# A change to a kernel

A Trainium2 kernel in Tile for eight cores. Each change is traced through the code before it is run; then its result is given, and at the end why.

## The inputs

From the reference program:

~~~python
D_MODEL = 1024
BATCH = 1
SEQ = 256
DEPTH = 2
CHUNK = 64
D_MIX = D_MODEL
N_SUB = 3
EPS = 1e-6
D_FF = ((8 * D_MODEL // 3 + 127) // 128) * 128
M_HEADS = 4
M_DQK = D_MODEL // 16
M_DV = D_MODEL // 8
M_WIDTH = M_HEADS * M_DV
GATE_CAP = 15.0
CONV_WIDTH = D_MODEL // 4
CONV_K = 3
A_HEADS = 4
A_KV_HEADS = 2
A_GROUP = A_HEADS // A_KV_HEADS
A_DH = D_MODEL // 16
A_WIDTH = A_HEADS * A_DH
WINDOW = 128
WIN_CHUNKS = WINDOW // CHUNK
N_BUCKETS = 32
MAX_DISTANCE = 128
SPLIT_SIZES = (M_HEADS * M_DQK, M_HEADS * M_DQK, M_WIDTH, M_HEADS, M_HEADS, M_WIDTH,
               CONV_WIDTH, CONV_WIDTH, CONV_WIDTH,
               A_HEADS * A_DH, A_KV_HEADS * A_DH, A_KV_HEADS * A_DH)
P_IN = sum(SPLIT_SIZES)
kernel_name = 'hybrid_mlstm_conv_swa_block'
_drawn_inputs = setup_float32
def setup_float32(seed: int = 0) -> dict:
    key = jax.random.key(0)
    ks = jax.random.split(key, 18)
    f32 = jnp.float32
    D = D_MODEL
    def nrm(k, shape, scale):
        return jax.random.normal(k, shape, f32) * scale
    return {
        'x': nrm(ks[0], (BATCH, SEQ, D), 1.0),
        'c': nrm(ks[1], (BATCH, D), 1.0),
        'ada_w': nrm(ks[2], (DEPTH, D, N_SUB * 3 * D), 0.5 * D ** -0.5),
        'ada_b': nrm(ks[3], (DEPTH, N_SUB * 3 * D), 0.01),
        'norm_pre': 1.0 + nrm(ks[4], (DEPTH, N_SUB, D), 0.05),
        'norm_post': 1.0 + nrm(ks[5], (DEPTH, N_SUB, D), 0.05),
        'ffn_w_gate': nrm(ks[6], (DEPTH, 2, D, D_FF), D ** -0.5),
        'ffn_w_up': nrm(ks[7], (DEPTH, 2, D, D_FF), D ** -0.5),
        'ffn_w_down': nrm(ks[8], (DEPTH, 2, D_FF, D), D_FF ** -0.5),
        'w_in': nrm(ks[9], (DEPTH, D, P_IN), D ** -0.5),
        'mlstm_igate_bias': nrm(ks[10], (DEPTH, M_HEADS), 0.1),
        'mlstm_fgate_bias': jnp.linspace(3.0, 6.0, M_HEADS, dtype=f32)[None, :]
                            + nrm(ks[11], (DEPTH, M_HEADS), 0.1),
        'mlstm_head_norm': 1.0 + nrm(ks[12], (DEPTH, M_WIDTH), 0.05),
        'conv_w': nrm(ks[13], (DEPTH, CONV_K, CONV_WIDTH), CONV_K ** -0.5),
        'attn_sinks': nrm(ks[14], (DEPTH, A_HEADS), 0.5),
        'rel_bias_table': nrm(ks[15], (N_BUCKETS, A_HEADS), 0.5),
        'w_out': nrm(ks[16], (DEPTH, D_MIX, D), D_MIX ** -0.5),
    }
def setup_float32(seed=0):
    import zlib
    import numpy as np
    out = dict(_drawn_inputs(seed))
    spreads = {}
    factors = {'mlstm_igate_bias': 64.0, 'attn_sinks': 8.0}
    for name, (base, spread) in spreads.items():
        noise = np.random.default_rng([zlib.crc32(name.encode()), seed]).standard_normal(out[name].shape)
        drawn = base * np.exp(spread * noise) if base else spread * noise
        out[name] = jnp.asarray(drawn.astype(out[name].dtype))
    for name, factor in factors.items():
        out[name] = (out[name] * factor).astype(out[name].dtype)
    return out
def setup_inputs():
    return {k: jnp.asarray(v).astype(jnp.bfloat16) for k, v in setup_float32(0).items()}
~~~

## The kernel

This version passes the check below.

~~~python
import ml_dtypes
import numpy as np
import concourse.bass as bass
from concourse import mybir
BF = mybir.dt.bfloat16
F32 = mybir.dt.float32
I32 = mybir.dt.int32
A = mybir.AluOpType
AF = mybir.ActivationFunctionType
AX = mybir.AxisListType
RG = [list(range(8))]
EPS = 1e-6
NB = 2
T = 128
DFF = 2816
FS = DFF // 8
FBLK = [(0, 128), (128, 128), (256, 96)]
MAGIC = float(0x5F3759DF)
def input_shard_spec():
    c = ("core_a", "core_b", "hbm")
    return {
        "ffn_w_gate": (None, None, None, c),
        "ffn_w_up": (None, None, None, c),
        "ffn_w_down": (None, None, c, None),
        "w_out": (None, c, None),
    }
def _bucket(rel):
    n = np.abs(rel)
    large = 8 + (np.log(np.maximum(n, 1) / 8) / np.log(128 / 8) * 8).astype(np.int32)
    large = np.minimum(large, 15)
    return (rel > 0).astype(np.int32) * 16 + np.where(n < 8, n, large)
def _consts():
    ident = np.eye(128, dtype=np.float32)
    s = np.arange(128)
    tri = np.where(s[:, None] > s[None, :], 1e30, 0.0).astype(np.float32)
    i = np.arange(128)[:, None]
    j = np.arange(256)[None, :]
    kc, qc = j // 64 - 2, i // 64
    amask = np.where((kc == qc) | (kc == qc - 1), 0.0, -1e30).astype(np.float32)
    rel = np.arange(384) - 255
    oh = (np.arange(32)[:, None] == _bucket(rel)[None, :]).astype(np.float32)
    return ident, tri, amask, oh
def kernel(tc, ins, outs):
    nc = tc.nc
    V, S, PE, SP, G = nc.vector, nc.scalar, nc.tensor, nc.sync, nc.gpsimd
    out = outs[0]
    pid = nc.partition_id()
    own = bass.ds(pid * 128, 128)
    from contextlib import ExitStack
    with ExitStack() as es:
        cst = es.enter_context(tc.sbuf_pool(name="cst", bufs=1))
        wk = es.enter_context(tc.sbuf_pool(name="wk", bufs=2))
        psp = es.enter_context(tc.psum_pool(name="psp", bufs=1))
        drp = nc.dram_tensor("bias_scratch", [2, 128, 384], BF)
        ET = mybir.EngineType
        es.enter_context(tc.manual_schedule(engines={ET.PE, ET.Activation, ET.DVE, ET.SP, ET.Pool}))
        def bank(tag, bufs, dt=F32):
            return psp.tile([128, 512 if dt == F32 else 1024], dt, name="ps_" + tag, tag=tag, bufs=bufs)
        def pa():
            return bank("A", 3)
        def pb():
            return bank("B", 2)
        def py_():
            return bank("Y", 2)
        c_id, c_tri, c_am, c_oh = _consts()
        kcst = cst.tile([128, 512], BF, name="kcst")
        ident, trim, am = kcst[:, 0:128], kcst[:, 128:256], kcst[:, 256:512]
        ohb = cst.tile([32, 384], BF, name="ohb")
        ones = cst.tile([128, 128], BF, name="ones")
        o1024 = cst.tile([128, 128], BF, name="o1024")
        o128 = cst.tile([128, 128], BF, name="o128")
        onesf = cst.tile([128, 128], F32, name="onesf")
        kc = cst.tile([128, 2], F32, name="kc")
        S.preload_act_table_set("natural_log_exp_and_others")
        V.memset(kc[:, 0:1], EPS)
        V.memset(kc[:, 1:2], 15.0)
        def after(i, *deps):
            for d in deps:
                tc.add_manual_dep(
                    i.ins, d.ins.name,
                    mybir.DependencyInfo(mybir.DependencyClass.Sync, mybir.DependencyReason.DATA),
                    reason="order",
                )
        chain = []
        def load(out, in_):
            d = SP.dma_start(out=out, in_=in_)
            chain.append(d)
            if len(chain) > 6:
                after(d, chain[-4 if len(chain) < 24 else -3])
        c8 = cst.tile([8, 128], BF, name="c8")
        k_cst = np.concatenate([c_id, c_tri, c_am], axis=1).astype(ml_dtypes.bfloat16)
        xs = cst.tile([32, 1024], BF, name="xs")
        vr0 = cst.tile([96, 128], BF, name="vr0")
        vr1 = cst.tile([72, 128], BF, name="vr1")
        vr2 = cst.tile([72, 128], BF, name="vr2")
        adw = [cst.tile([128, 3, 8, 384], BF, name=f"adw{l}") for l in range(2)]
        def load_ada(l, i):
            src = ins["ada_w"][l].rearrange("(k p) f -> p k f", p=128)
            for hk in range(2):
                k = slice(hk * 4, hk * 4 + 4)
                load(adw[l][:, i, k], src[:, k, bass.ds(pid * 384 + i * 3072, 384)])
        wg, wu, wd = [], [], []
        for s in range(4):
            wg.append(cst.tile([128, 8, FS], BF, name=f"wg{s}"))
            wu.append(cst.tile([128, 8, FS], BF, name=f"wu{s}"))
            wd.append(cst.tile([128, 3, 1024], BF, name=f"wd{s}"))
        def load_ffn(s):
            l, i = divmod(s, 2)
            for hk in range(2):
                for w, n in ((wg, "ffn_w_gate"), (wu, "ffn_w_up")):
                    k = slice(hk * 4, hk * 4 + 4)
                    load(w[s][:, k], ins[n][l, i].rearrange("(k p) f -> p k f", p=128)[:, k])
            load(wd[s][:, 0:2], ins["ffn_w_down"][l, i, 0:256].rearrange("(k p) f -> p k f", p=128))
            load(wd[s][0:96, 2], ins["ffn_w_down"][l, i, 256:352])
        win = [cst.tile([128, 8, 384], BF, name=f"win{l}") for l in range(2)]
        w8 = [cst.tile([128, 8, 8], BF, name=f"w8{l}") for l in range(2)]
        wo = [cst.tile([128, 1024], BF, name=f"wo{l}") for l in range(2)]
        for l in range(2):
            G.memset(win[l][:, :, 192:256], 0.0)
            G.memset(win[l][:, :, 320:384], 0.0)
        def load_win(l):
            src = ins["w_in"][l].rearrange("(k p) f -> p k f", p=128)
            load(w8[l][:], src[:, :, 1024:1032])
            load(wo[l][:], ins["w_out"][l])
            prev = []
            def ld(c0, n, off):
                if c0 == 0:
                    prev[:] = chain[-3:-1]
                d = SP.dma_start(out=win[l][:, :, c0:c0 + n], in_=src[:, :, bass.ds(off, n)])
                after(d, prev[-2])
                prev.append(d)
            with tc.If(pid < 4) as c1:
                ld(0, 64, pid * 64)
                ld(64, 64, pid * 64 + 256)
                ld(128, 128, pid * 128 + 1032)
                ld(256, 128, pid * 128 + 512)
            with c1.Else():
                with tc.If(pid < 6) as c2:
                    ld(0, 128, pid * 128 + (1544 - 512))
                    ld(128, 128, pid * 128 + (1800 - 512))
                    ld(256, 128, pid * 128 + (2056 - 512))
                with c2.Else():
                    ld(0, 128, pid * 128 + (2312 - 768))
                    ld(128, 64, pid * 64 + (2568 - 384))
                    ld(256, 64, pid * 64 + (2696 - 384))
        SP.dma_start(out=c8[:], in_=ins["c"].rearrange("a (k p) -> (a k) p", p=128))
        S.dma_start(out=kcst[:], in_=nc.inline_tensor(k_cst, name="k_cst")[:, :])
        load_ada(0, 0)
        for b in range(NB):
            S.dma_start(out=xs[b * 16:b * 16 + 16], in_=ins["x"][0, bass.ds(pid * 16 + b * 128, 16)])
        S.dma_start(out=vr1[0:72], in_=ins["ada_b"][0].rearrange("(k p) -> k p", p=128))
        S.dma_start(out=vr0[0:48], in_=ins["norm_pre"].rearrange("l s (k p) -> (l s k) p", p=128))
        S.dma_start(out=vr0[48:96], in_=ins["norm_post"].rearrange("l s (k p) -> (l s k) p", p=128))
        gs_b = cst.tile([128, 3, 8], BF, name="gs_b")
        gb = cst.tile([128, 2, 2], F32, name="gb")
        sk = cst.tile([128, 2, 2], F32, name="sk")
        nsk = cst.tile([128, 2, 2], F32, name="nsk")
        tb_ = cst.tile([32, 4], BF, name="tb_")
        h4 = pid % 4
        g2 = pid % 2
        load_ffn(0)
        SP.dma_start(out=tb_[:], in_=ins["rel_bias_table"][:, :])
        SP.dma_start(out=ohb[:], in_=nc.inline_tensor(c_oh.astype(ml_dtypes.bfloat16), name="k_oh")[:, :])
        for j, n in enumerate(("mlstm_igate_bias", "mlstm_fgate_bias", "attn_sinks")):
            SP.dma_start(out=gs_b[:, j], in_=ins[n].rearrange("l h -> (l h)").unsqueeze(0).to_broadcast([128, 8]))
        vr3 = cst.tile([8, 128], BF, name="vr3")
        SP.dma_start(out=vr3[0:2], in_=ins["mlstm_head_norm"][:, bass.ds((pid % 4) * 128, 128)])
        SP.dma_start(out=vr3[2:8], in_=ins["conv_w"].rearrange("l k f -> (l k) f")[:, bass.ds((pid % 2) * 128, 128)])
        def loads1():
            load_ada(0, 1)
            load_win(0)
        def loads2():
            load_ada(0, 2)
            bias_back()
            load_ffn(1)
        def loads3():
            SP.dma_start(out=vr2[:], in_=ins["ada_b"][1].rearrange("(k p) -> k p", p=128))
            load_ada(1, 0)
            load_ffn(2)
            load_ada(1, 1)
            load_win(1)
            load_ada(1, 2)
            load_ffn(3)
        V.memset(ones[:], 1.0)
        V.memset(o1024[:], 1.0 / 1024)
        V.memset(o128[:], 1.0 / 128)
        V.memset(onesf[:], 1.0)
        def sigmoid(o, x, scale=-1.0):
            S.activation(o, x, AF.Exp, scale=scale)
            S.activation(o, o, AF.Ln, bias=1.0)
            S.activation(o, o, AF.Exp, scale=-1.0)
        cT = cst.tile([128, 8], BF, name="cT")
        pt = bank("T", 1, BF)
        PE.transpose(pt[:, 0:8], c8[:], ident[0:8, 0:8])
        cf = wk.tile([128, 2, 8], F32, name="cf")
        V.tensor_scalar(cf[:, 0], pt[:, 0:8], -80.0, None, op0=A.max)
        sigmoid(cf[:, 1], cf[:, 0])
        V.tensor_tensor(cT[:], pt[:, 0:8], cf[:, 1], op=A.mult)
        vc0 = cst.tile([128, 96], F32, name="vc0")
        vc1 = cst.tile([128, 72], F32, name="vc1")
        vc3 = cst.tile([128, 8], F32, name="vc3")
        vc2 = cst.tile([128, 72], F32, name="vc2")
        def vtrans(vc, vr, n):
            p = bank("T", 1, BF)
            PE.transpose(p[:, 0:n], vr[0:n], ident[0:n, 0:n])
            V.tensor_copy(vc[:, 0:n], p[:, 0:n])
        av = cst.tile([128, 6, 8], F32, name="av")
        bv = cst.tile([128, 6, 8], F32, name="bv")
        cv = cst.tile([128, 6, 8], F32, name="cv")
        def exchange(*xs_):
            outs_ = [x[0] for x in xs_]
            with tc.collective(replica_groups=RG, shared_outs=outs_, sems=len(xs_)) as cc:
                incs = []
                for (dst, src, kind), r in zip(xs_, cc.sems):
                    pat = {"repeat": "R p f -> S p R f"} if kind == "ag" else {"rearrange": "R p S f -> S p R f"}
                    incs.append(cc.remote_dma_broadcast_einops(dst, src, remote_sem=r, **pat))
                for (dst, src, kind), r, inc in zip(xs_, cc.sems, incs):
                    cc.wait_inc(r, inc, acquire=[dst])
        msg = {}
        def mods_mm(s):
            l, i = divmod(s, 3)
            pm = bank("T", 1)
            for q in range(3):
                for k in range(8):
                    PE.matmul(pm[:, q:q + 1], lhsT=adw[l][:, i, k, q * 128:q * 128 + 128], rhs=cT[:, k:k + 1], start=k == 0, stop=k == 7)
            ms = wk.tile([128, 3], F32, name="ms")
            V.tensor_copy(ms[:], pm[:, 0:3])
            mg = wk.tile([128, 8, 3], F32, name="mg")
            msg[s] = mg
            return (mg[:], ms[:], "ag")
        def mods_post(s):
            l, i = divmod(s, 3)
            vb = (vc1, vc2)[l]
            mm = wk.tile([128, 8, 3], F32, name="mm")
            V.tensor_tensor(mm[:], msg[s][:], vb[:, 24 * i:24 * i + 24].rearrange("p (r f) -> p r f", f=3), op=A.add)
            m = mm[:].rearrange("p r f -> p (r f)")
            V.scalar_tensor_tensor(av[:, s], m[:, 8:16], 1.0, vc0[:, 8 * s:8 * s + 8], op0=A.add, op1=A.mult)
            V.tensor_copy(bv[:, s], m[:, 0:8])
            V.scalar_tensor_tensor(cv[:, s], m[:, 16:24], 1.0, vc0[:, 48 + 8 * s:56 + 8 * s], op0=A.add, op1=A.mult)
        xT = [cst.tile([128, 8, 16], F32, name=f"xT{b}") for b in range(NB)]
        hsh = [None] * NB
        def bk(v):
            return v.unsqueeze(2).to_broadcast([128, 8, 16])
        def tk(v):
            return v.unsqueeze(1).to_broadcast([128, 8, 16])
        def sqr(src, nm):
            sq = wk.tile([128, 8, 16], BF, name="sq" + nm)
            S.activation(sq[:], src, AF.Square)
            return sq
        def stats(sq, p=None):
            p = bank("Y", 2) if p is None else p
            for k in range(8):
                PE.matmul(p[:, 0:16], lhsT=o1024[:], rhs=sq[:, k], start=k == 0, stop=k == 7)
            return p
        def rsq(p, nm):
            r = wk.tile([128, 16], F32, name="rs" + nm)
            S.activation(r[:], p[:, 0:16], AF.Ln, bias=kc[:, 0:1])
            S.activation(r[:], r[:], AF.Exp, scale=-0.5)
            return r
        def t816(nm, dt=F32):
            return wk.tile([128, 8, 16], dt, name=nm)
        def new_h(b):
            hsh[b] = wk.tile([128, 8, 16], BF, name=f"hsh{b}")
        def apply_h(b, s, xa, r):
            u = t816("hu")
            V.tensor_tensor(u[:], xa[:], tk(r[:]), op=A.mult)
            V.tensor_tensor(hsh[b][:], u[:], bk(bv[:, s]), op=A.add)
        ysrc = [None] * NB
        class Steps:
            def __init__(self, d):
                self.d = d
            def __call__(self, *names):
                for n in names:
                    if n in self.d:
                        self.d[n]()
        ALL = "total sq1 cy st1 ln1 ex1 tt x sq2 xa st2 ln2 ex2 u h".split()
        def P2(b, s, yr):
            st = {}
            def total():
                py = bank("Y", 2)
                for r in range(8):
                    PE.matmul(py[:, 0:128], lhsT=ident, rhs=yr[:, r], start=r == 0, stop=r == 7)
                st["py"] = py[:, 0:128].rearrange("p (k t) -> p k t", k=8)
                st["ps"] = bank("Y", 2)
            def stat():
                st["p"] = stats(st["sq"], st["ps"])
            def ln(nm):
                st["r"] = wk.tile([128, 16], F32, name="rs" + nm)
                S.activation(st["r"][:], st["p"][:, 0:16], AF.Ln, bias=kc[:, 0:1])
            def ex():
                S.activation(st["r"][:], st["r"][:], AF.Exp, scale=-0.5)
            def xa():
                st["xa"] = t816("xa")
                V.tensor_tensor(st["xa"][:], xT[b][:], bk(av[:, s + 1]), op=A.mult)
            def sqa():
                st["sq"] = sqr(st["py"], "a")
            def cy():
                st["cy"] = t816("cy")
                V.tensor_tensor(st["cy"][:], st["py"], bk(cv[:, s]), op=A.mult)
            def sqb():
                st["sq"] = sqr(xT[b][:], "b")
            def hu():
                st["u"] = t816("hu")
                V.tensor_tensor(st["u"][:], st["xa"][:], tk(st["r"][:]), op=A.mult)
            def hb():
                V.tensor_tensor(hsh[b][:], st["u"][:], bk(bv[:, s + 1]), op=A.add)
            def tt():
                st["tt"] = t816("tt")
                V.tensor_tensor(st["tt"][:], st["cy"][:], tk(st["r"][:]), op=A.mult)
            def xadd():
                V.tensor_tensor(xT[b][:], xT[b][:], st["tt"][:], op=A.add)
            d = dict(total=total, sq1=sqa, cy=cy, st1=stat, ln1=lambda: ln("a"), ex1=ex, tt=tt, x=xadd)
            if s < 5:
                d.update(sq2=sqb, xa=xa, st2=stat, ln2=lambda: ln("b"), ex2=ex, u=hu, h=hb)
            return Steps(d)
        def warm(n):
            p = bank("T", 1)
            for _ in range(n):
                PE.matmul(p[:, 0:512], lhsT=ident, rhs=kcst[:], start=True, stop=True)
        def down(b, wt, rhs):
            ys = wk.tile([128, 8, 8, 16], BF, name=f"ys{b}", bufs=1)
            ps = [pb(), pb()]
            for hb in range(2):
                for jj in range(4):
                    fb = hb * 4 + jj
                    PE.matmul(ps[hb][:, jj * 128:jj * 128 + 128], lhsT=wt(fb), rhs=rhs, start=True, stop=True)
                evac(ys, ps, hb)
            ysrc[b] = ys[:].rearrange("p s j i -> p s (j i)")
        def hblk(hT, k):
            return hT[:, :, k * 16:k * 16 + 16]
        def ffn1(b, s, f, hT, z):
            act = wk.tile([128, 3, 128], BF, name="act")
            g01, gu2, u01 = pa(), pa(), pa()
            def mm(o_, w, j):
                o, n = FBLK[j]
                for k in range(8):
                    PE.matmul(o_[0:n], lhsT=w[:, k, o:o + n], rhs=hblk(hT, k), start=k == 0, stop=k == 7)
            gc = wk.tile([128, 384], F32, name="gc")
            sg = wk.tile([128, 384], F32, name="sg")
            c01, c2 = (slice(0, 128), slice(0, 256)), (slice(0, 96), slice(256, 384))
            actf = act[:].rearrange("p j t -> p (j t)")
            def sig(c, i):
                if i == 0:
                    S.activation(sg[c], gc[c], AF.Exp, scale=-1.0)
                elif i == 1:
                    S.activation(sg[c], sg[c], AF.Ln, bias=1.0)
                else:
                    S.activation(sg[c], sg[c], AF.Exp, scale=-1.0)
            mm(g01[:, 0:128], wg[f], 0)
            mm(g01[:, 128:256], wg[f], 1)
            V.tensor_scalar(gc[c01], g01[c01], -80.0, None, op0=A.max)
            z("total", "sq1", "cy")
            mm(gu2[:, 0:128], wg[f], 2)
            sig(c01, 0)
            V.tensor_scalar(gc[c2], gu2[0:96, 0:128], -80.0, None, op0=A.max)
            sig(c01, 1)
            z("st1", "ln1")
            mm(u01[:, 0:128], wu[f], 0)
            sig(c01, 2)
            z("ex1")
            sig(c2, 0)
            V.tensor_tensor(gc[c01], gc[c01], sg[c01], op=A.mult)
            mm(u01[:, 128:256], wu[f], 1)
            sig(c2, 1)
            z("tt")
            sig(c2, 2)
            mm(gu2[:, 128:256], wu[f], 2)
            V.tensor_tensor(actf[c01], gc[c01], u01[c01], op=A.mult)
            z("x", "sq2")
            V.tensor_tensor(gc[c2], gc[c2], sg[c2], op=A.mult)
            z("xa")
            V.tensor_tensor(actf[c2], gc[c2], gu2[0:96, 128:256], op=A.mult)
            ys = wk.tile([128, 8, 8, 16], BF, name=f"ys{b}", bufs=1)
            ps = [pb(), pb()]
            def dn(hb, k):
                n = FBLK[k][1]
                for jj in range(4):
                    fb = hb * 4 + jj
                    PE.matmul(ps[hb][:, jj * 128:jj * 128 + 128], lhsT=wd[f][0:n, k, fb * 128:fb * 128 + 128], rhs=act[0:n, k], start=k == 0 and jj == 0, stop=k == 2, skip_group_check=True)
            dn(0, 0)
            dn(0, 1)
            z("st2", "ln2", "ex2", "u", "h")
            dn(1, 0)
            dn(0, 2)
            evac(ys, ps, 0)
            dn(1, 1)
            dn(1, 2)
            evac(ys, ps, 1)
            ysrc[b] = ys[:].rearrange("p s j i -> p s (j i)")
        def evac(ys, ps, hb):
            for eng, j0, j1 in (((S, 0, 4),), ((V, 0, 2), (S, 2, 4)))[hb]:
                dst = ys[:, :, hb * 4 + j0:hb * 4 + j1, :].rearrange("p s j i -> p j s i")
                src = ps[hb][:, j0 * 128:j1 * 128].rearrange("p (j s i) -> p j s i", j=j1 - j0, s=8)
                (S.copy if eng is S else V.tensor_copy)(dst, src)
        wrep = [cst.tile([128, 2, 8, 128], BF, name=f"wrep{l}") for l in range(2)]
        kT = [cst.tile([64, 256], BF, name=f"kT{l}") for l in range(2)]
        vv = [cst.tile([128, 2, 128], BF, name=f"vv{l}") for l in range(2)]
        Gc = [cst.tile([128, 256], F32, name=f"Gc{l}") for l in range(2)]
        Mx = [cst.tile([128, 256], F32, name=f"Mx{l}") for l in range(2)]
        acol = [cst.tile([128, 2], F32, name=f"acol{l}") for l in range(2)]
        uc = [cst.tile([128, 258], F32, name=f"uc{l}") for l in range(2)]
        akT = [cst.tile([128, 256], BF, name=f"akT{l}") for l in range(2)]
        vz = [cst.tile([128, 2, 192], BF, name=f"vz{l}") for l in range(2)]
        bias = cst.tile([128, 2, 256], F32, name="bias")
        for l in range(2):
            G.memset(uc[l][:, 0:2], 0.0)
            G.memset(vz[l][:], 0.0)
        bbs = []
        def bias_out():
            tb2 = cst.tile([32, 2], BF, name="tb2")
            V.tensor_copy(tb2[:], tb_[:, bass.ds(g2 * 2, 2)])
            for h in range(2):
                p = bank("T", 1)
                PE.matmul(p[:, 0:384], lhsT=tb2[:, h:h + 1].to_broadcast([32, 128]), rhs=ohb[:], start=True, stop=True)
                rb = wk.tile([128, 384], BF, name="rb")
                V.tensor_copy(rb[:], p[:, 0:384])
                SP.dma_start(out=drp[h], in_=rb[:])
        def bias_back():
            for h in range(2):
                bb = wk.tile([128, 256], BF, name="bb")
                SP.dma_start(out=bb[:], in_=bass.AP(drp, h * 128 * 384 + 127, [[383, 128], [1, 256]]))
                bbs.append(bb)
        def mixer_setup():
            for l in range(2):
                V.tensor_copy(gb[:, l, 0:1], gs_b[:, 0, bass.ds(h4 + 4 * l, 1)])
                V.tensor_copy(gb[:, l, 1:2], gs_b[:, 1, bass.ds(h4 + 4 * l, 1)])
                V.tensor_copy(sk[:, l], gs_b[:, 2, bass.ds(g2 * 2 + 4 * l, 2)])
            V.tensor_scalar(nsk[:], sk[:], -1.0, None, op0=A.mult)
            vtrans(vc3, vr3, 8)
        def make_wrep(l):
            for q in range(2):
                G.tensor_copy(wrep[l][:, q], w8[l][:, :, bass.ds(h4 + 4 * q, 1)].to_broadcast([128, 8, 128]))
        def proj(o_, w, hT):
            for k in range(8):
                PE.matmul(o_, lhsT=w[:, k], rhs=hblk(hT, k), start=k == 0, stop=k == 7)
        class Lazy:
            def __init__(self, make):
                self.make, self.t = make, None
            def __getitem__(self, k):
                if self.t is None:
                    self.t = self.make()
                return self.t[k]
        def sb(n, shape=(128, 128), dt=F32, **k):
            return Lazy(lambda: wk.tile(list(shape), dt, name=n, **k))
        def held(t):
            G.memset(t[:, 0:1] if len(t.shape) == 2 else t[:, 0, 0:1], 0.0)
            return t
        def mlstm(b, l, hT, mx):
            tb = slice(b * 128, b * 128 + 128)
            w = win[l]
            tf, ti, ab, jk, mt, fl, gs, da, ng = map(sb, ("tf", "ti", "ab", "jk", "mt", "fl", "gs", "da", "ng"))
            D = sb("D", (128, 2, 128))
            P = sb("P", (128, 2, 128), BF)
            qT = sb("qT", (64, 128), BF)
            vf = sb("vf", dt=BF)
            sn = sb("sn", dt=BF)
            if b == 0:
                fl, gs = (held(wk.tile([128, 128], F32, name=n)) for n in ("fl", "gs"))
                P = held(wk.tile([128, 2, 128], BF, name="P"))
            else:
                tf, ti = (held(wk.tile([128, 128], F32, name=n)) for n in ("tf", "ti"))
            pf, pi_, po, pv, pk = (Lazy(pa) for _ in range(5))
            if b == 0:
                pi_, pk = po, pf
            st = {}
            def act(o, i, f, **k):
                return lambda: S.activation(o[:], i[:], f, **k)
            def qTc():
                V.tensor_copy(qT[:], pv[0:64, 0:128])
            def kTc():
                V.tensor_copy(kT[l][:, tb], pv[64:128, 0:128])
            def scG():
                gi = 0.0 if b == 0 else Gc[l][:, 127:128]
                V.tensor_tensor_scan(Gc[l][:, tb], onesf[:], tf[:], gi, op0=A.mult, op1=A.add)
            def scM():
                mi = -1e30 if b == 0 else Mx[l][:, 127:128]
                V.tensor_tensor_scan(Mx[l][:, tb], onesf[:], ab[:], mi, op0=A.mult, op1=A.max)
            def fpc():
                for j in range(b + 1):
                    PE.matmul(pk[:, 256 + j * 128:256 + j * 128 + 128], lhsT=kT[l][:, j * 128:j * 128 + 128], rhs=qT[:], start=True, stop=True)
            def vtT():
                st["vt"] = bank("T", 1, BF)
                PE.transpose(st["vt"][:, 0:128], vf[:], ident)
            def fD():
                if b == 1:
                    S.activation(D[:, 0], Mx[l][:, tb], AF.Exp, scale=-1.0, bias=acol[l][:, 0:1])
                S.activation(D[:, b], mt[:], AF.Exp, scale=-1.0, bias=acol[l][:, b:b + 1])
            def fP():
                for j in range(b + 1):
                    V.scalar_tensor_tensor(P[:, j], pk[:, 256 + j * 128:256 + j * 128 + 128], 0.125, D[:, j], op0=A.mult, op1=A.mult)
            def pdn():
                st["pq"] = bank("B", 2)
                for c, lt in ((128, lambda j: ones[:]), (0, lambda j: vv[l][:, j])):
                    for j in range(b + 1):
                        PE.matmul(st["pq"][:, c:c + 128], lhsT=lt(j), rhs=P[:, j], start=j == 0, stop=j == b)
            def pq(c):
                return st["pq"][:, c:c + 128]
            return Steps(dict(
                pf=lambda: proj(pf[:, 0:128], wrep[l][:, 1], hT),
                tfc=lambda: V.tensor_scalar(tf[:], pf[:, 0:128], gb[:, l, 1:2], -600.0, op0=A.add, op1=A.max),
                pi=lambda: proj(pi_[:, 0:128], wrep[l][:, 0], hT),
                tic=lambda: V.tensor_scalar(ti[:], pi_[:, 0:128], gb[:, l, 0:1], -600.0, op0=A.add, op1=A.max),
                Ef=act(tf, tf, AF.Exp, scale=-2.0 / 15),
                Lf=act(tf, tf, AF.Ln, bias=1.0),
                Xf=act(tf, tf, AF.Exp, scale=-1.0),
                E2f=act(tf, tf, AF.Exp, scale=-30.0, bias=kc[:, 1:2]),
                L2f=act(tf, tf, AF.Ln, bias=1.0),
                Ei=act(ti, ti, AF.Exp, scale=-2.0 / 15),
                Li=act(ti, ti, AF.Ln, bias=1.0),
                Xi=act(ti, ti, AF.Exp, scale=-1.0),
                qk=lambda: proj(pv[:, 0:128], w[:, :, 0:128], hT),
                v=lambda: proj(po[:, 128:256], w[:, :, 256:384], hT),
                o=lambda: proj(po[:, 256:384], w[:, :, 128:256], hT),
                qTc=qTc, kTc=kTc, G=scG, M=scM,
                ab=lambda: V.scalar_tensor_tensor(ab[:], ti[:], 30.0, Gc[l][:, tb], op0=A.mult, op1=A.add),
                pc=fpc,
                vfc=lambda: S.copy(vf[:], po[:, 128:256]),
                vtT=vtT,
                vvc=lambda: S.copy(vv[l][:, b], st["vt"][:, 0:128]),
                mt=lambda: V.tensor_tensor(mt[:], Mx[l][:, tb], trim, op=A.add),
                jk=lambda: V.scalar_tensor_tensor(jk[:], ab[:], 1.0, ident, op0=A.mult, op1=A.mult, accum_out=acol[l][:, b:b + 1]),
                D=fD,
                fl=lambda: V.tensor_tensor(fl[:], Gc[l][:, tb], Mx[l][:, tb], op=A.subtract),
                flE=act(fl, fl, AF.Exp, bias=kc[:, 1:2]),
                P=fP, pdn=pdn,
                abs=lambda: S.activation(da[:], pq(128), AF.Abs),
                sn=lambda: S.activation(sn[:], pq(0), AF.Square),
                pm=lambda: PE.matmul(pq(256), lhsT=o128[:], rhs=sn[:], start=True, stop=True),
                gs0=lambda: V.tensor_scalar(gs[:], po[:, 256:384], -80.0, None, op0=A.max),
                gs1=act(gs, gs, AF.Exp, scale=-1.0),
                gs2=act(gs, gs, AF.Ln, bias=1.0),
                gs3=act(gs, gs, AF.Exp, scale=-1.0),
                dmax=lambda: V.tensor_tensor(da[:], da[:], fl[:], op=A.max),
                dsq=lambda: V.scalar_tensor_tensor(da[:], da[:], EPS, da[:], op0=A.mult, op1=A.mult),
                add=lambda: V.tensor_tensor(da[:], da[:], pq(256), op=A.add),
                Ln=act(da, da, AF.Ln),
                Exp=act(da, da, AF.Exp, scale=-0.5),
                ng=lambda: V.scalar_tensor_tensor(ng[:], pq(0), vc3[:, l:l + 1], gs[:], op0=A.mult, op1=A.mult),
                mx=lambda: V.tensor_tensor(mx[:], da[:], ng[:], op=A.mult),
            ))
        def conv(b, l, hT, mx):
            o = 2 + b * 128
            w = win[l]
            pb3, pcx = Lazy(pa), Lazy(pa)
            u = uc[l]
            cw = 2 + 3 * l
            x_ = sb("xsc")
            y = sb("yc")
            def c2():
                proj(pcx[:, 0:128], w[:, :, 128:256], hT)
                proj(pcx[:, 128:256], w[:, :, 256:384], hT)
            def fy():
                V.tensor_scalar(y[:], u[:, o:o + 128], vc3[:, cw + 2:cw + 3], None, op0=A.mult)
                V.scalar_tensor_tensor(y[:], u[:, o - 1:o + 127], vc3[:, cw + 1:cw + 2], y[:], op0=A.mult, op1=A.add)
                V.scalar_tensor_tensor(y[:], u[:, o - 2:o + 126], vc3[:, cw:cw + 1], y[:], op0=A.mult, op1=A.add)
                V.tensor_tensor(mx[:], pb3[:, 0:128], y[:], op=A.mult)
            return Steps(dict(
                c1=lambda: proj(pb3[:, 0:128], w[:, :, 0:128], hT),
                c2=c2,
                x=lambda: S.copy(x_[:], pcx[:, 128:256]),
                u=lambda: V.tensor_tensor(u[:, o:o + 128], pcx[:, 0:128], x_[:], op=A.mult),
                y=fy,
            ))
        def attn(b, l, hT, mx):
            tb = slice(b * 128, b * 128 + 128)
            w = win[l]
            nk = 128 * (b + 1)
            j0 = 256 - nk
            pcs, p2, p3 = Lazy(pa), Lazy(pa), Lazy(pa)
            qz = sb("qz", (128, 2, 128), BF)
            vf = sb("vfa", dt=BF)
            pp = sb("pp", (128, 2, 256), BF, bufs=1)
            if b == 0:
                pp = held(wk.tile([128, 2, 256], BF, name="pp", bufs=1))
            pT = sb("pT", (128, 2, 256), BF, bufs=1)
            ss = sb("ss", (128, 2, 256), bufs=1)
            m = sb("m", (128, 2, 2))
            rr = sb("rr", (128, 2, 4))
            st = {}
            def kc_():
                S.copy(akT[l][0:64, tb], p2[0:64, 0:128])
                S.copy(akT[l][64:128, tb], p2[0:64, 0:128])
            def qzc():
                V.memset(qz[:], 0.0)
                V.tensor_copy(qz[0:64, 0], p3[0:64, 0:128])
                V.tensor_copy(qz[64:128, 1], p3[64:128, 0:128])
            def fpc():
                for h in range(2):
                    PE.matmul(pcs[:, h * 256:h * 256 + nk], lhsT=qz[:, h], rhs=akT[l][:, 0:nk], start=True, stop=True)
            def fss():
                if b == 0 and l == 0:
                    for h in range(2):
                        V.tensor_tensor(bias[:, h], bbs[h][:], am, op=A.add)
                V.scalar_tensor_tensor(ss[:, :, 0:nk], pcs[:].rearrange("p (h k) -> p h k", h=2)[:, :, 0:nk], 0.125, bias[:, :, j0:256], op0=A.mult, op1=A.add)
            def vt():
                st["vt"] = bank("T", 1, BF)
                PE.transpose(st["vt"][:, 0:128], vf[:], ident)
            def fmax():
                V.tensor_reduce(m[:, :, 0:1], ss[:, :, 0:nk], axis=AX.X, op=A.max)
                V.scalar_tensor_tensor(m[:, :, 1], m[:, :, 0], -1.0, nsk[:, l], op0=A.mult, op1=A.min)
            def fex():
                for h in range(2):
                    S.activation(ss[:, h, 0:nk], ss[:, h, 0:nk], AF.Exp, bias=m[:, h, 1:2], accum_out=rr[:, h, 0:1])
                    S.activation(rr[:, h, 1:2], sk[:, l, h:h + 1], AF.Exp, bias=m[:, h, 1:2])
            def frr():
                V.tensor_tensor(rr[:, :, 2], rr[:, :, 0], rr[:, :, 1], op=A.add)
                V.reciprocal(rr[:, :, 3], rr[:, :, 2])
            def fpp():
                for h in range(2):
                    V.tensor_scalar(pp[:, h, 0:nk], ss[:, h, 0:nk], rr[:, h, 3:4], None, op0=A.mult)
            def fpt():
                st["pt"] = bank("T", 1, BF)
                for h in range(2):
                    for j in range(b + 1):
                        PE.transpose(st["pt"][:, h * 256 + j * 128:h * 256 + j * 128 + 128], pp[:, h, j * 128:j * 128 + 128], ident)
            def fpo():
                st["po"] = bank("B", 2)
                for h in range(2):
                    for j in range(b + 1):
                        c0 = 64 if h == 0 else 0
                        PE.matmul(st["po"][:, 0:128], lhsT=vz[l][:, j, c0:c0 + 128], rhs=pT[:, h, j * 128:j * 128 + 128], start=h == 0 and j == 0, stop=h == 1 and j == b)
            return Steps(dict(
                k=lambda: proj(p2[:, 0:128], w[:, :, 128:256], hT),
                kc=kc_,
                q=lambda: proj(p3[:, 0:128], w[:, :, 0:128], hT),
                qzc=qzc,
                v=lambda: proj(p2[:, 128:256], w[:, :, 256:384], hT),
                vf=lambda: S.copy(vf[:], p2[:, 128:256]),
                pc=fpc, ss=fss, vt=vt,
                vzc=lambda: V.tensor_copy(vz[l][:, b, 64:128], st["vt"][:, 0:64]),
                max=fmax, ex=fex, rr=frr, pp=fpp, pt=fpt,
                pT=lambda: V.tensor_copy(pT[:, :, 0:nk], st["pt"][:, 0:512].rearrange("p (h k) -> p h k", h=2)[:, :, 0:nk]),
                po=fpo,
                mx=lambda: V.tensor_copy(mx[:], st["po"][:, 0:128]),
            ))
        ORDER = dict(
            m=dict(
                A="a.pf a.tfc a.Ef a.pi a.tic a.Lf z.total z.sq1 z.cy a.Ei a.Xf a.qk z.st1 a.E2f a.Li z.ln1 a.L2f z.ex1 a.Xi a.v a.o a.qTc a.kTc a.G z.tt a.ab z.x a.pc a.vfc a.vtT z.sq2 a.M z.xa a.vvc z.st2 W2 z.ln2 a.mt a.jk z.ex2 a.D z.u a.fl z.h a.gs0 a.P a.flE a.gs1 a.gs2 a.gs3",
                B="a.pdn a.abs a.sn a.dmax a.ng a.pm a.dsq a.add a.Ln a.Exp a.mx b.pf b.tfc b.Ef b.pi b.tic b.Lf b.Ei b.Xf",
                C="b.qk b.E2f b.Li b.L2f b.Xi b.v b.o b.qTc b.kTc b.G b.ab b.pc b.vfc b.vtT z.total b.M z.sq1 z.cy b.vvc b.mt b.jk z.st1 b.D z.ln1 b.fl b.gs0 z.ex1 b.P z.tt b.pdn z.x b.flE b.abs b.sn z.sq2 b.dmax b.pm z.st2 W2 p.post z.xa b.dsq z.ln2 b.add b.gs1 z.ex2 b.gs2 b.Ln z.u b.gs3 b.Exp z.h b.ng b.mx",
            ),
            c=dict(
                A="a.c1 z.total z.sq1 z.cy a.c2 z.st1 z.ln1 z.ex1 z.tt z.x z.sq2 z.xa z.st2 z.ln2 a.x z.ex2 z.u z.h a.u a.y W4",
                B="",
                C="b.c1 b.c2 b.x b.u b.y W4 z.total z.sq1 z.cy z.st1 z.ln1 z.ex1 z.tt z.x z.sq2 p.post z.xa z.st2 z.ln2 z.ex2 z.u z.h",
            ),
            t=dict(
                A="a.k a.kc z.total a.q z.sq1 z.cy a.qzc z.st1 z.ln1 a.v z.ex1 a.pc a.vf z.tt z.x z.sq2 a.vt z.xa a.ss z.st2 W2 z.ln2 a.max z.ex2 z.u z.h a.ex a.vzc a.rr a.pp",
                B="a.pt a.pT a.po a.mx",
                C="b.k b.kc b.q b.qzc b.v b.pc b.vf b.ss b.vt b.max b.ex b.vzc W2 z.total z.sq1 z.cy b.rr b.pp z.st1 z.ln1 z.ex1 b.pt z.tt z.x z.sq2 b.pT p.post z.xa b.po z.st2 b.mx z.ln2 z.ex2 z.u z.h",
            ),
        )
        def run(order, env):
            for w in order.split():
                if w[0] == "W":
                    warm(int(w[1:]))
                else:
                    p, n = w.split(".")
                    if p != "z":
                        assert n in env[p].d, w
                    env[p](n)
        def arms(part, envs):
            with tc.If(pid < 4) as c1:
                run(ORDER["m"][part], envs["m"])
            with c1.Else():
                with tc.If(pid < 6) as c2:
                    run(ORDER["c"][part], envs["c"])
                with c2.Else():
                    run(ORDER["t"][part], envs["t"])
        def roles(b, l, hT):
            mx = held(wk.tile([128, 128], BF, name=f"mx{b}"))
            return mx, {r: f(b, l, hT, mx) for r, f in (("m", mlstm), ("c", conv), ("t", attn))}
        m0 = mods_mm(0)
        exchange(m0)
        px = bank("T", 1, BF)
        for k in range(8):
            PE.transpose(px[:, k * 32:k * 32 + 32], xs[:, k * 128:k * 128 + 128], ident[0:32, 0:32])
        for b in range(NB):
            V.tensor_copy(xT[b][:], px[:, 0:256].rearrange("p (k b t) -> p k b t", k=8, b=2)[:, :, b])
        vtrans(vc1, vr1, 72)
        vtrans(vc0, vr0, 96)
        for q in (48, 64, 72, 88):
            V.tensor_scalar(vc0[:, q:q + 8], vc0[:, q:q + 8], 0.5, None, op0=A.mult)
        sqs = [sqr(xT[b][:], "b") for b in range(NB)]
        sts = [stats(q) for q in sqs]
        rss = [rsq(p, "b") for p in sts]
        loads1()
        mods_post(0)
        hT = [None, None]
        def new_hT(b):
            hT[b] = wk.tile([128, 8, 128], BF, name=f"hT{b}", tag=f"rx{b}")
            return (hT[b][:], hsh[b][:].rearrange("p k t -> p (k t)"), "ag")
        for b in range(NB):
            new_h(b)
            xa = t816("xa")
            V.tensor_tensor(xa[:], xT[b][:], bk(av[:, 0]), op=A.mult)
            apply_h(b, 0, xa, rss[b])
        exchange(new_hT(0), new_hT(1))
        warm(5)
        def a2a(b):
            yr = wk.tile([128, 8, 128], BF, name=f"yr{b}", tag=f"rx{b}")
            return yr, (yr[:], ysrc[b], "a2a")
        def ffn_step(b, s, ex, z):
            l, i = divmod(s, 3)
            ffn1(b, s, 2 * l + i // 2, hT[b], z)
        def next_mods(s):
            if s == 5:
                return []
            if s == 2:
                vtrans(vc2, vr2, 72)
            return [mods_mm(s + 1)]
        def tail_of(b, s, yr):
            if s < 5:
                new_h(b)
            return P2(b, s, yr)
        none = Steps({})
        yr1 = None
        for s in range(6):
            l, i = divmod(s, 3)
            z = none
            if s > 0:
                h0 = new_hT(0)
                if i == 1:
                    mx0, ra = roles(0, l, hT[0])
                yr, e = a2a(1)
                exchange(h0, e)
                z = tail_of(1, s - 1, yr)
            if i != 1:
                ffn_step(0, s, None, z)
                mm = next_mods(s)
                warm(2)
                if s == 0:
                    bias_out()
                    loads2()
                    mixer_setup()
                yr, e = a2a(0)
                exchange(*([new_hT(1)] if s > 0 else []), e, *mm)
                if s == 0:
                    make_wrep(0)
                if s == 2:
                    make_wrep(1)
                if mm:
                    mods_post(s + 1)
                z = tail_of(0, s, yr)
                ffn_step(1, s, None, z)
                warm(2)
                if s == 0:
                    loads3()
            else:
                arms("A", {r: dict(a=ra[r], z=z) for r in ra})
                h1 = new_hT(1)
                mx1, rb = roles(1, l, hT[1])
                exchange(h1)
                arms("B", {r: dict(a=ra[r], b=rb[r]) for r in ra})
                down(0, lambda fb: wo[l][:, fb * 128:fb * 128 + 128], mx0[:])
                mm = next_mods(s)
                yr, e = a2a(0)
                exchange(e, *mm)
                z = tail_of(0, s, yr)
                post = Steps(dict(post=lambda: mods_post(s + 1)))
                arms("C", {r: dict(b=rb[r], z=z, p=post) for r in ra})
                down(1, lambda fb: wo[l][:, fb * 128:fb * 128 + 128], mx1[:])
                warm(1)
        def out_src(b):
            xb = t816("xb", BF)
            V.tensor_copy(xb[:], xT[b][:])
            pt = bank("A", 3, BF)
            for k in range(8):
                PE.transpose(pt[0:16, k * 128:k * 128 + 128], xb[:, k], ident)
            xt = wk.tile([16, 1024], BF, name="xt", bufs=1)
            V.tensor_copy(xt[:, 0:512], pt[0:16, 0:512])
            S.copy(xt[:, 512:1024], pt[0:16, 512:1024])
            og = adw[b][0:16].rearrange("p a k f -> p (a k f)")[:, 0:8192].rearrange("p (r f) -> p r f", r=8)
            return og, (og, xt[:], "ag")
        def out_dst(b, og):
            SP.dma_start(out=out[0, b * 128:b * 128 + 128].rearrange("(r i) f -> i r f", i=16), in_=og)
        yr = wk.tile([128, 8, 128], BF, name="yr1", tag="rx1")
        xg0, ex0 = out_src(0)
        exchange((yr[:], ysrc[1], "a2a"), ex0)
        P2(1, 5, yr)(*ALL)
        out_dst(0, xg0)
        xg1, ex1 = out_src(1)
        exchange(ex1)
        out_dst(1, xg1)
~~~

## The check

Each version is built for the chip and then run in the instruction-level simulator with its race detector on. The run must end, and the outputs must be finite and agree with the reference within bounds. A version can fail by a data race, a semaphore race, a deadlock, NaN or inf, wrong values, a read of memory that it has not written, or a refusal by the build. The simulator fills memory that was never written with NaN and refuses most reads of bytes that still belong to an earlier tile. Tile gives a tile its slot at its first write; tiles of one tag take their slots in the order in which the code first writes them, while other ready work may be reordered; a deadlock over slots is found when the kernel is built. The race detector takes semaphore waits and drains, with what follows from them, as order. Queue order serves between TensorE's matmuls and transposes, except in the row-tile case below; on another engine it does not order a compute instruction's write after an earlier compute instruction's read, whatever the distance. It also counts as data races, when nothing orders them, two engines on one PSUM bank and 32-partition quadrant, reads included; two matmuls from different row tiles of one tiling mode into one bank and quadrant; and two Pool instructions in which different Q7 cores both read or both write the same 16 partitions, the cores being counted from each operand's start partition. A wait on an engine's compute instruction covers its earlier compute instructions. Most reads of SBUF or PSUM bytes last written under another tensor's name are refused, padding included.

## Change 1, to the kernel above

~~~diff
--- before.py
+++ after.py
@@ -317,15 +317,13 @@
             p = bank("T", 1)
             for _ in range(n):
                 PE.matmul(p[:, 0:512], lhsT=ident, rhs=kcst[:], start=True, stop=True)
-        def down(b, wt, rhs):
-            ys = wk.tile([128, 8, 8, 16], BF, name=f"ys{b}", bufs=1)
+        def down(b, wt, rhs, ys):
             ps = [pb(), pb()]
             for hb in range(2):
                 for jj in range(4):
                     fb = hb * 4 + jj
                     PE.matmul(ps[hb][:, jj * 128:jj * 128 + 128], lhsT=wt(fb), rhs=rhs, start=True, stop=True)
                 evac(ys, ps, hb)
-            ysrc[b] = ys[:].rearrange("p s j i -> p s (j i)")
         def hblk(hT, k):
             return hT[:, :, k * 16:k * 16 + 16]
         def ffn1(b, s, f, hT, z):
@@ -442,8 +440,8 @@
                 return self.t[k]
         def sb(n, shape=(128, 128), dt=F32, **k):
             return Lazy(lambda: wk.tile(list(shape), dt, name=n, **k))
-        def held(t):
-            G.memset(t[:, 0:1] if len(t.shape) == 2 else t[:, 0, 0:1], 0.0)
+        def held(t, e=G):
+            e.memset(t[:, 0:1] if len(t.shape) == 2 else t[:, 0, 0:1], 0.0)
             return t
         def mlstm(b, l, hT, mx):
             tb = slice(b * 128, b * 128 + 128)
@@ -462,6 +460,10 @@
             pf, pi_, po, pv, pk = (Lazy(pa) for _ in range(5))
             if b == 0:
                 pi_, pk = po, pf
+            else:
+                pi_, pk = pf, pf
+                po, pv, pf = held(pa(), V), held(pa(), V), held(pa(), V)
+                pi_ = pk = pf
             st = {}
             def act(o, i, f, **k):
                 return lambda: S.activation(o[:], i[:], f, **k)
@@ -635,19 +637,19 @@
             ))
         ORDER = dict(
             m=dict(
-                A="a.pf a.tfc a.Ef a.pi a.tic a.Lf z.total z.sq1 z.cy a.Ei a.Xf a.qk z.st1 a.E2f a.Li z.ln1 a.L2f z.ex1 a.Xi a.v a.o a.qTc a.kTc a.G z.tt a.ab z.x a.pc a.vfc a.vtT z.sq2 a.M z.xa a.vvc z.st2 W2 z.ln2 a.mt a.jk z.ex2 a.D z.u a.fl z.h a.gs0 a.P a.flE a.gs1 a.gs2 a.gs3",
-                B="a.pdn a.abs a.sn a.dmax a.ng a.pm a.dsq a.add a.Ln a.Exp a.mx b.pf b.tfc b.Ef b.pi b.tic b.Lf b.Ei b.Xf",
-                C="b.qk b.E2f b.Li b.L2f b.Xi b.v b.o b.qTc b.kTc b.G b.ab b.pc b.vfc b.vtT z.total b.M z.sq1 z.cy b.vvc b.mt b.jk z.st1 b.D z.ln1 b.fl b.gs0 z.ex1 b.P z.tt b.pdn z.x b.flE b.abs b.sn z.sq2 b.dmax b.pm z.st2 W2 p.post z.xa b.dsq z.ln2 b.add b.gs1 z.ex2 b.gs2 b.Ln z.u b.gs3 b.Exp z.h b.ng b.mx",
+                A="a.pf a.tfc a.Ef a.pi a.tic a.Lf z.total z.sq1 z.cy a.Ei a.Xf a.qk z.st1 a.E2f a.Li z.ln1 a.L2f z.ex1 a.Xi a.v a.o a.qTc a.kTc a.G z.tt a.ab z.x a.pc a.vfc a.vtT z.sq2 a.M z.xa a.vvc z.st2 W3 z.ln2 a.mt a.jk z.ex2 a.D z.u a.fl z.h a.gs0 a.P a.flE a.gs1 W2",
+                B="a.pdn a.abs a.sn a.gs2 a.dmax a.dsq a.pm a.add a.gs3 a.Ln a.Exp a.ng b.pf b.tfc b.Ef b.pi b.tic a.mx b.Lf b.qk b.Ei b.Xf a.down b.v b.E2f b.Li b.o b.L2f b.Xi",
+                C="b.qTc b.kTc b.G b.ab b.pc b.vfc b.vtT z.total b.M z.sq1 z.cy b.vvc b.mt b.jk z.st1 b.D z.ln1 b.fl b.gs0 z.ex1 b.P z.tt b.pdn z.x b.flE b.abs b.sn z.sq2 b.dmax b.pm z.st2 W2 p.post z.xa b.dsq z.ln2 b.add b.gs1 z.ex2 b.gs2 b.Ln z.u b.gs3 b.Exp z.h b.ng b.mx b.down",
             ),
             c=dict(
                 A="a.c1 z.total z.sq1 z.cy a.c2 z.st1 z.ln1 z.ex1 z.tt z.x z.sq2 z.xa z.st2 z.ln2 a.x z.ex2 z.u z.h a.u a.y W4",
-                B="",
-                C="b.c1 b.c2 b.x b.u b.y W4 z.total z.sq1 z.cy z.st1 z.ln1 z.ex1 z.tt z.x z.sq2 p.post z.xa z.st2 z.ln2 z.ex2 z.u z.h",
+                B="a.down",
+                C="b.c1 b.c2 b.x b.u b.y b.down W3 z.total z.sq1 z.cy z.st1 z.ln1 z.ex1 z.tt z.x z.sq2 p.post z.xa z.st2 z.ln2 z.ex2 z.u z.h",
             ),
             t=dict(
-                A="a.k a.kc z.total a.q z.sq1 z.cy a.qzc z.st1 z.ln1 a.v z.ex1 a.pc a.vf z.tt z.x z.sq2 a.vt z.xa a.ss z.st2 W2 z.ln2 a.max z.ex2 z.u z.h a.ex a.vzc a.rr a.pp",
-                B="a.pt a.pT a.po a.mx",
-                C="b.k b.kc b.q b.qzc b.v b.pc b.vf b.ss b.vt b.max b.ex b.vzc W2 z.total z.sq1 z.cy b.rr b.pp z.st1 z.ln1 z.ex1 b.pt z.tt z.x z.sq2 b.pT p.post z.xa b.po z.st2 b.mx z.ln2 z.ex2 z.u z.h",
+                A="a.k a.kc z.total a.q z.sq1 z.cy a.qzc z.st1 z.ln1 a.v z.ex1 a.pc a.vf z.tt z.x z.sq2 a.vt z.xa a.ss z.st2 W3 z.ln2 a.max z.ex2 z.u z.h a.ex a.vzc a.rr a.pp",
+                B="a.pt a.pT a.po a.mx a.down",
+                C="b.k b.kc b.q b.qzc b.v b.pc b.vf b.ss b.vt b.max b.ex b.vzc W2 z.total z.sq1 z.cy b.rr b.pp z.st1 z.ln1 z.ex1 b.pt z.tt z.x z.sq2 b.pT p.post z.xa b.po z.st2 b.mx b.down z.ln2 z.ex2 z.u z.h",
             ),
         )
         def run(order, env):
@@ -669,7 +671,13 @@
                     run(ORDER["t"][part], envs["t"])
         def roles(b, l, hT):
             mx = held(wk.tile([128, 128], BF, name=f"mx{b}"))
-            return mx, {r: f(b, l, hT, mx) for r, f in (("m", mlstm), ("c", conv), ("t", attn))}
+            ys = wk.tile([128, 8, 8, 16], BF, name=f"ys{b}", bufs=1)
+            G.memset(ys[:, 0, 0, 0:1], 0.0)
+            ysrc[b] = ys[:].rearrange("p s j i -> p s (j i)")
+            rs = {r: f(b, l, hT, mx) for r, f in (("m", mlstm), ("c", conv), ("t", attn))}
+            for r in rs.values():
+                r.d["down"] = lambda: down(b, lambda fb: wo[l][:, fb * 128:fb * 128 + 128], mx[:], ys)
+            return rs
         m0 = mods_mm(0)
         exchange(m0)
         px = bank("T", 1, BF)
@@ -720,9 +728,9 @@
             z = none
             if s > 0:
                 h0 = new_hT(0)
+                yr, e = a2a(1)
                 if i == 1:
-                    mx0, ra = roles(0, l, hT[0])
-                yr, e = a2a(1)
+                    ra = roles(0, l, hT[0])
                 exchange(h0, e)
                 z = tail_of(1, s - 1, yr)
             if i != 1:
@@ -749,17 +757,15 @@
             else:
                 arms("A", {r: dict(a=ra[r], z=z) for r in ra})
                 h1 = new_hT(1)
-                mx1, rb = roles(1, l, hT[1])
+                rb = roles(1, l, hT[1])
                 exchange(h1)
                 arms("B", {r: dict(a=ra[r], b=rb[r]) for r in ra})
-                down(0, lambda fb: wo[l][:, fb * 128:fb * 128 + 128], mx0[:])
                 mm = next_mods(s)
                 yr, e = a2a(0)
                 exchange(e, *mm)
                 z = tail_of(0, s, yr)
                 post = Steps(dict(post=lambda: mods_post(s + 1)))
                 arms("C", {r: dict(b=rb[r], z=z, p=post) for r in ra})
-                down(1, lambda fb: wo[l][:, fb * 128:fb * 128 + 128], mx1[:])
                 warm(1)
         def out_src(b):
             xb = t816("xb", BF)
~~~

### Trace

1. The hunks in order.
 - `down` takes `ys` as a parameter and no longer creates it or sets `ysrc`.
 - `held` gains an engine argument.
 - `mlstm` for b == 1 takes three PSUM tiles of tag A up front, `po, pv, pf = held(pa(), V), held(pa(), V), held(pa(), V)`, and aliases `pi_ = pk = pf`.
 - `ORDER` moves a.gs2 and a.gs3 into part B and the b projections and gate activations from C into B. It adds a.down and b.down to every arm and changes warm counts.
 - `roles` creates `ys{b}`, memsets one column on Pool, sets `ysrc[b]`, adds `down` to each role and returns only `rs`.
 - The main loop moves `a2a(1)` ahead of `roles(0, ...)` and drops both outer `down` calls.

2. New `down`. `r.d["down"] = lambda: down(b, lambda fb: wo[l][...], mx[:], ys)` closes over `b`, `l`, `mx` and `ys`, all locals of that `roles` call. The loop name `r` is not inside the lambda, so late binding does no harm. `d` is the dictionary held by `Steps`, so the assert in `run` finds "down" for all three roles.

3. Coverage of `ys`. hb=0 writes j 0 to 3 through ScalarE. hb=1 writes j 4, 5 on VectorE and 6, 7 on ScalarE. Each covers all s and i, so all 1024 columns are written in every arm. Exactly one arm runs per core, and each has one a.down in B and one b.down in C. The Pool memset covers one column, later overwritten by ScalarE; it is a plain tile write, so the write-after-write is tracked.

4. Does `G.memset(ys[:, 0, 0, 0:1], 0.0)` hit a buffer still being sent? `ys0` has bufs=1. At s=1 its predecessor is step 0's `ys0`, sent in `exchange(*..., e, *mm)`, and the new tile's first write waits for that tile's release. `ys1` is retaken after arms A; its predecessor is sent by `exchange(h0, e)` at the top of the same step. That send is issued earlier and waits on nothing after it, so the memset can be late but closes no cycle. The source read belongs to the old tile's accessors, which previously gated ScalarE's evacuation in the same way.

5. `ysrc` after the move. At s=1, `a2a(1)` captures `ysrc[1]` of the ffn before `roles(0)` sets `ysrc[0]`. `roles(1)` replaces `ysrc[1]` only after that exchange. `a2a(0)` after B takes the `ysrc[0]` set by `roles(0)`. `a2a(1)` at s=2 takes the mixer's `ys1`. All four match the data wanted.

6. Held PSUM tiles: legality. `V.memset(t[:, 0:1], 0.0)` is a 4-byte write to PSUM by VectorE, which the Trainium skill's PSUM page allows; Pool would have been illegal, and the engine argument avoids it. Does the memset disturb accumulation? Every `proj` begins with `start=k == 0`, which overwrites, and VectorE writes leave the written-bits alone. No.

7. Aliases for b=1. `pf[:, 0:128]` is written by b.pf, read by b.tfc, written again by b.pi and read by b.tic. The order in B is "b.pf b.tfc b.Ef b.pi b.tic", so each value is consumed before the overwrite, and Tile gives TensorE the wait. `pk` uses columns 256 + j*128 for j = 0, 1, thus 256:512 of the same bank, in C after both reads. `po` holds v in 128:256 and o in 256:384, `pv` holds qk in 0:128. Groups are sequential and closed, so a later `start` clears bits but no unfinished sum. fP reads 256:512, all written.

8. Slots of tag A, bufs=3. Part A's m arm uses three A tiles: pf (also pk), po (also pi_) and pv. a.gs0, a.P and a.kTc are their last reads and all remain in A, so deferring gs2 and gs3, which touch only `gs`, keeps no bank alive. After arms A all three slots can go to po, pv, pf. Part B needs no further A bank: down uses B, transposes use T. `mods_mm` uses T and `total` uses Y.

9. Part C, arms c and t. conv b=1 needs two A tiles and attn b=1 needs three, while po, pv, pf fill the tag. Is that a slot deadlock? Their accessors are the outer memsets and the m arm, which is traced first; the last are b.gs0, b.P and b.kTc in that arm. Nothing in c, t or after the If touches them. A release that depends on all accessors can therefore precede the c arm's first write in code order. In part A the c arm already takes A slots that the sibling m arm also writes. The difference is that these tiles are born outside the If; were their release placed only after the whole If, c would find no slot and the build would report a deadlock. The lines placing the release are not printed, so this stays a risk without a finding.

10. On a conv core, is pb3's TensorE write ordered after VectorE's memset of the same bank? The memset is an accessor, hence in the release. VectorE also runs evac in B after it, and `mods_mm`'s VectorE copies; a later TensorE wait on any of those covers the memset. Closed.

11. Part B, m, tag B with bufs=2. a.pdn takes one as `pq`. a.abs, a.sn, a.pm, a.add and a.ng use it, all before a.down. down's `ps[0]` takes the other slot; `ps[1]` waits for a.ng, earlier on VectorE. No instruction before a.ng waits for down, so no cycle exists. In t, `po` of tag B is read by a.mx before a.down. In C, b.ng (m) and b.mx (t) likewise precede b.down.

12. Values in part B. `gs` and `fl` for b=0 are held, and gs1 in A, gs2 and gs3 in B run in sequence before a.ng. The sequence a.dmax, a.dsq, a.pm, a.add, a.Ln, a.Exp, then a.ng and a.mx computes the same formula: sn precedes pm, dsq needs only da, and a.add follows pm. b's f chain runs Ef, Lf, Xf, E2f, L2f and its i chain Ei, Li, Xi, each in order. `tf` and `ti` for b=1 are held, so b.G and b.ab in C read them. b.qk, b.v, b.o read `hT[1]` after `exchange(h1)`, and `win` is already loaded for part A.

13. Crossing into C: b.qTc and b.kTc read `pv`, b.vfc and b.gs0 read `po`; both are held tiles, written in B by the same cores that read them in C. `qT`, `vf`, `P`, `fl` and `gs` for b=1 are first written in C. No unwritten read appears.

14. Arms c and t: conv's `mx` is written by a.y in A and read by a.down in B; `mx` is held. b.down follows b.y and b.mx. Warm calls use tag T with bufs=1: in m part A, W3 follows a.vvc and the final W2 follows the last T reader; in t, W3 follows a.vt while a.vzc still reads T after it.

15. That last place: t part A runs a.vt (T written), W3 (new T tile), then a.vzc (reads the old tile). With one slot, W3's first matmul waits for a.vzc. Before a.vzc on VectorE come z.xa, a.ss, a.max, z.u and z.h; z.u needs z.ex2, which needs z.ln2 and z.st2. z.st2 precedes W3 on TensorE, and a.pc precedes a.ss. No VectorE step there needs TensorE work after W3, so it drains. The old W2 stood in the same place; only the count changes. Part C's b.vt precedes W2 with b.vzc ahead of it.

16. Weighing. Values, operands, collective sources, the B and T slots and tile lifetimes all close. The riskiest access is the c and t arms' first A-bank write in part C while po, pv, pf were taken outside the If. It closes on the m arm holding their last accessors and being traced first. The remaining doubt is a slot deadlock at build. The forecast is a pass.

Verdict before the run: it passes the check (chance of passing: 66 in 100).

### Result

The version deadlocked.

~~~text
concourse.bass_interp.DeadlockException: Deadlock detected!
Tile ps_A_1345 (needed by I-1344, BassTileConditionalBlock from kernel.py::668) is waiting for a slot of tag 'A' of pool 'psp' (bufs=3); all of that tag's slots are held by ps_A_1062, ps_A_1064, ps_A_1066.
If the tiles on a line above must be live at the same time, raise bufs= for their tag or give some of them another tag.
Core 0 deadlocked waiting for tile slot ps_A_1345 (space=PSUM, bytes=262144, tag=Some("A_psp_108")) in instruction I-1344
~~~

## Trying a fix

Step 9's risk is the fault: ps_A_1062, 1064 and 1066 are likely the `held` banks, whose numbers leave room for the memsets. They outlive the `If`, so the inner block I-1344 cannot place ps_A_1345 for conv. All b=1 roles must share those banks; bufs=4 would exceed eight PSUM banks.

~~~diff
--- before.py
+++ after.py
@@ -444,5 +444,5 @@
             e.memset(t[:, 0:1] if len(t.shape) == 2 else t[:, 0, 0:1], 0.0)
             return t
-        def mlstm(b, l, hT, mx):
+        def mlstm(b, l, hT, mx, banks):
             tb = slice(b * 128, b * 128 + 128)
             w = win[l]
@@ -458,11 +458,6 @@
             else:
                 tf, ti = (held(wk.tile([128, 128], F32, name=n)) for n in ("tf", "ti"))
-            pf, pi_, po, pv, pk = (Lazy(pa) for _ in range(5))
-            if b == 0:
-                pi_, pk = po, pf
-            else:
-                pi_, pk = pf, pf
-                po, pv, pf = held(pa(), V), held(pa(), V), held(pa(), V)
-                pi_ = pk = pf
+            po, pv, pf = banks
+            pi_, pk = po if b == 0 else pf, pf
             st = {}
             def act(o, i, f, **k):
@@ -541,8 +536,8 @@
                 mx=lambda: V.tensor_tensor(mx[:], da[:], ng[:], op=A.mult),
             ))
-        def conv(b, l, hT, mx):
+        def conv(b, l, hT, mx, banks):
             o = 2 + b * 128
             w = win[l]
-            pb3, pcx = Lazy(pa), Lazy(pa)
+            pb3, pcx = banks[:2]
             u = uc[l]
             cw = 2 + 3 * l
@@ -564,10 +559,10 @@
                 y=fy,
             ))
-        def attn(b, l, hT, mx):
+        def attn(b, l, hT, mx, banks):
             tb = slice(b * 128, b * 128 + 128)
             w = win[l]
             nk = 128 * (b + 1)
             j0 = 256 - nk
-            pcs, p2, p3 = Lazy(pa), Lazy(pa), Lazy(pa)
+            pcs, p2, p3 = banks
             qz = sb("qz", (128, 2, 128), BF)
             vf = sb("vfa", dt=BF)
@@ -675,5 +670,6 @@
             G.memset(ys[:, 0, 0, 0:1], 0.0)
             ysrc[b] = ys[:].rearrange("p s j i -> p s (j i)")
-            rs = {r: f(b, l, hT, mx) for r, f in (("m", mlstm), ("c", conv), ("t", attn))}
+            banks = [held(pa(), V) for _ in range(3)] if b == 1 else None
+            rs = {r: f(b, l, hT, mx, banks or [Lazy(pa) for _ in range(3)]) for r, f in (("m", mlstm), ("c", conv), ("t", attn))}
             for r in rs.values():
                 r.d["down"] = lambda: down(b, lambda fb: wo[l][:, fb * 128:fb * 128 + 128], mx[:], ys)
~~~

Part C then takes no new tag A tile in any arm: conv needs two of the three shared banks and attention all three. For b=0 each role keeps separate lazy banks, as before. Every bank column read in an arm is first written there, or in part B for the m role. The new risk is ordering of shared banks across sibling arms, as already happens with `mx`. A hidden fault in the moved `down` calls remains possible, but a pass is likelier. Chance of passing: 80 in 100.

The patched version passed the check.

The pass confirms that sharing three banks removes the slot deadlock and shows no second fault; the patched version was not run on a chip. The patch cures the fault and keeps the moved projections and the `down` calls in the arms. "All b=1 roles must share those banks" is too strong: evacuating the b=1 projections to held SBUF tiles before part C should also free the slots, though that was not tried. For b=1, conv's third bank is now held unused.

## Why change 1 failed

Tile's documented handling decides the case: a tile's release depends on all its accessors, and an If is scheduled as one unit. A tile written before the outer If and used in its m arm is therefore still live in the Else. In the kernel before the change, each A tile of the m arm was first written and last read inside one arm of one part.

On a chip. The build stops while the instructions are being ordered, so no program exists and nothing reaches a chip.

The trace in hindsight. Step 9 asked the right question and then excused it: "A release that depends on all accessors can therefore precede the c arm's first write in code order." Being traced first does not end the m arm's accesses before the sibling Else, because both lie inside one scheduled unit.

The comparison with part A did not carry over: there the A tiles are born and die inside one arm. Step 9 named that difference and left it as a risk, blaming lines not printed. Step 16 then said it "closes".

The count was available: 3 slots, 3 tiles first written before part B and still used by the m arm in part C, and 2 fresh tiles wanted by the c arm and 3 by the t arm. Step 10 took up ordering on a bank that conv could not yet obtain. Its question becomes live only in the patched version, where conv writes a bank after VectorE's memset, and the check accepts that.

To carry over. When tiles are made live across an If by a write before it, and an arm still uses them, count their tag's slots as taken in every arm of that If, and check that no sibling arm needs a fresh tile of the same tag beyond what is left.
